# A change to a kernel

A Trainium2 kernel in raw Bass. Each change is traced through the code before it is run; then its result is given, and at the end why.

## The inputs

From the reference program:

~~~python
D_MODEL = 1024
BATCH = 1
SEQ = 128
DEPTH = 1
DEC_BATCH = 1
DEC_SEQ = 512
PAST_LEN = 256
GRID_W = 64
N_HEADS = 8
HEAD_DIM = 64
V_HEAD_DIM = 2 * HEAD_DIM
Q_WIDTH = N_HEADS * 2 * HEAD_DIM
ATTN_WIDTH = N_HEADS * V_HEAD_DIM
ROPE_AXIS_DIM = HEAD_DIM // 2
ROPE_BASE = 10000.0
Q_BLOCK = 128
CHUNK = 128
GMLP_WIDTH = D_MODEL
N_GMLP_GROUPS = 8
GMLP_GROUP_DIM = GMLP_WIDTH // N_GMLP_GROUPS
N_EXPERTS = 16
EC_CAPACITY_FACTOR = 2
D_EXPERT = 2048
IN_WIDTH = 2 * Q_WIDTH + ATTN_WIDTH + 2 * GMLP_WIDTH + 2 * D_MODEL
EPS = 1e-6
kernel_name = "hybrid_diffattn_gmlp_ecmoe_prefix_step"
_drawn_inputs = setup_inputs
def setup_inputs(seed: int = 0) -> dict:
    key = jax.random.key(seed)
    ks = jax.random.split(key, 32)
    f32 = jnp.float32
    nrm = lambda k, shape, s: jax.random.normal(k, shape, f32) * s
    D = D_MODEL
    return {
        'x_prompt': nrm(ks[0], (BATCH, SEQ, D), 1.0),
        'x_sample': nrm(ks[1], (DEC_BATCH, DEC_SEQ, D), 1.0),
        'cache_k': nrm(ks[2], (DEC_BATCH, DEPTH, PAST_LEN, N_HEADS, 2, HEAD_DIM), 1.0),
        'cache_v': nrm(ks[3], (DEC_BATCH, DEPTH, PAST_LEN, N_HEADS, V_HEAD_DIM), 1.0),
        'c': nrm(ks[4], (DEC_BATCH, D), 1.0),
        'c_ctx': nrm(ks[5], (D,), 1.0),
        'w_ada': nrm(ks[6], (DEPTH, D, 6 * D), D ** -0.5),
        'b_ada': nrm(ks[7], (DEPTH, 6 * D), 0.02),
        'norm1_g': 1.0 + nrm(ks[8], (DEPTH, D), 0.02),
        'norm2_g': 1.0 + nrm(ks[9], (DEPTH, D), 0.02),
        'w_in': nrm(ks[10], (DEPTH, D, IN_WIDTH), D ** -0.5),
        'q_norm_g': 1.0 + nrm(ks[11], (DEPTH, HEAD_DIM), 0.02),
        'k_norm_g': 1.0 + nrm(ks[12], (DEPTH, HEAD_DIM), 0.02),
        'lambda_q1': nrm(ks[13], (DEPTH, HEAD_DIM), 0.1),
        'lambda_k1': nrm(ks[14], (DEPTH, HEAD_DIM), 0.1),
        'lambda_q2': nrm(ks[15], (DEPTH, HEAD_DIM), 0.1),
        'lambda_k2': nrm(ks[16], (DEPTH, HEAD_DIM), 0.1),
        'subln_g': 1.0 + nrm(ks[17], (DEPTH, V_HEAD_DIM), 0.02),
        'gmlp_ln_g': 1.0 + nrm(ks[18], (DEPTH, GMLP_WIDTH), 0.02),
        'gmlp_ln_b': nrm(ks[19], (DEPTH, GMLP_WIDTH), 0.02),
        'w_spatial': nrm(ks[20], (DEPTH, N_GMLP_GROUPS, CHUNK, CHUNK), CHUNK ** -0.5),
        'b_spatial': 1.0 + nrm(ks[21], (DEPTH, N_GMLP_GROUPS, CHUNK), 0.02),
        'w_out': nrm(ks[22], (DEPTH, D, D), D ** -0.5),
        'w_router': nrm(ks[23], (DEPTH, D, N_EXPERTS), D ** -0.5),
        'w_gate_e': nrm(ks[24], (DEPTH, N_EXPERTS, D, D_EXPERT), D ** -0.5),
        'w_up_e': nrm(ks[25], (DEPTH, N_EXPERTS, D, D_EXPERT), D ** -0.5),
        'w_down_e': nrm(ks[26], (DEPTH, N_EXPERTS, D_EXPERT, D), D_EXPERT ** -0.5),
    }
def setup_inputs(seed=0):
    import zlib
    import numpy as np
    out = dict(_drawn_inputs(seed))
    spreads = {}
    factors = {'norm1_g': 3.367,
     'norm2_g': 2.952,
     'q_norm_g': 8.0,
     'k_norm_g': 3.112,
     'lambda_q1': 4.781,
     'lambda_k1': 5.044,
     'lambda_q2': 4.768,
     'lambda_k2': 4.994,
     'subln_g': 3.882,
     'gmlp_ln_g': 5.567,
     'gmlp_ln_b': 5.296,
     'b_spatial': 4.607}
    for name, (base, spread) in spreads.items():
        noise = np.random.default_rng([zlib.crc32(name.encode()), seed]).standard_normal(out[name].shape)
        drawn = base * np.exp(spread * noise) if base else spread * noise
        out[name] = __import__('jax').numpy.asarray(drawn.astype(out[name].dtype))
    for name, factor in factors.items():
        out[name] = (out[name] * factor).astype(out[name].dtype)
    return out
~~~

## The kernel

This version passes the check below. Parts that the changes do not touch are left out, as marked.

~~~python
from contextlib import ExitStack
import numpy as np
import concourse.bass as bass
from concourse import mybir
F32 = mybir.dt.float32
F32R = mybir.dt.float32r
U32 = mybir.dt.uint32
ALU = mybir.AluOpType
ACT = mybir.ActivationFunctionType
AX = mybir.AxisListType
P = 128
D = 1024
KT = D // P
LAT = 512
CTX = 128
NL = LAT // P
NT = NL + CTX // P
TOK = LAT + CTX
# ... lines 19 to 23 left out
G = 8
E = 16
FE = 2048
CAP_L = 2 * LAT // E
CAP_C = 2 * CTX // E
# ... lines 29 to 32 left out
CW = 512
# ... lines 34 to 56 left out
RAW_SLOT = [OWN_SLOT[n] if n in OWN_SLOT else (n - 2 if n > NRAW else n) % NRAW if n < 2 * FIRST_K else n % NRAW if n < 2 * FIRST_B else n % 2 for n in range(PRE)]
NOWN = 8
RAW_BEFORE = [RAW_SLOT.count(s) for s in range(NRAWE + NOWN)]
def raw_before(n):
    before = [m for m in range(n) if RAW_SLOT[m] == RAW_SLOT[n]]
# ... lines 62 to 67 left out
SPLIT = [n for n in range(PRE) if BLOCKS[n // 2][0] != "ada"]
SPLIT_AT = {n: i for i, n in enumerate(SPLIT)}
# ... lines 70 to 73 left out
def split_before(n):
    before = [m for m in SPLIT[:SPLIT_AT[n]] if split_slot(m) == split_slot(n)]
# ... lines 76 to 84 left out
PIECES = piece_plan()
PIECE_AT = {(a, i): n for n, (a, i, _) in enumerate(PIECES)}
RING = 6
# ... lines 88 to 95 left out
    return sum(1 for p in PIECES[:n] if p[2] == who)
# ... lines 97 to 105 left out
    return sum(1 for m in range(n + 1) if stores_of(m) == 0)
# ... lines 107 to 117 left out
def unit_groups(u):
    h, t = u // NT, u % NT
    own = groups_a(u - 2) if u >= 2 else []
    qk = [group_qk(h + 1, t - 1)] if 1 <= t <= GROUPS_QK and h + 1 < H else []
    return own, qk
TRANSPOSED = [group_qk(0, g) for g in range(GROUPS_QK)]
# ... lines 124 to 130 left out
    return sum(1 for p in TRANSPOSED[:n] if p[0] == what)
# ... lines 132 to 142 left out
ES = 16
STRIP = 32
COLS_X = CAP_L + STRIP
PARTS_X = COLS_X // STRIP
QUARTER = D // 4
PARTS = (2, 0, 1)
# ... lines 149 to 177 stand in the diff
GROUP = [range(NL), range(NL, NT)]
def pieces_of(step):
    if step[0] in "WX":
# ... lines 181 to 189 stand in the diff
    row = np.repeat(np.arange(LAT // GRID_W, dtype=np.float32), GRID_W)[:, None] * inv
    col = np.tile(np.arange(GRID_W, dtype=np.float32), LAT // GRID_W)[:, None] * inv
    ang = np.concatenate([row, row, col, col], axis=-1).astype(np.float32)
# ... lines 193 to 206 left out
    return {"rope": rope.reshape(P, -1), "ident": ident, "hilo": hilo, "pick": pick.reshape(P, -1), "quarter": quarter}
def trunk_program(nc, A, O_y, O_ys, O_k, O_v):
    def scratch(name, shape):
        return nc.dram_tensor(name, shape, F32, kind="Internal").ap()
    q_d, k_d, v_d = (scratch(n, [TOK, D]) for n in ("q_scr", "k_scr", "v_scr"))
    xn_d = scratch("xn_scr", [TOK, D])
    gate_d = scratch("gate_scr", [2, 2, D])
    w_ada = A["w_ada"].rearrange("z k n -> (z k) n")
    w_in = A["w_in"].rearrange("z k n -> (z k) n")
    w_out = A["w_out"].rearrange("z k n -> (z k) n")
    w_gate = A["w_gate_e"].rearrange("z e (k p) n -> (z e) p k n", p=P)
    w_up = A["w_up_e"].rearrange("z e (k p) n -> (z e) p k n", p=P)
    w_down = A["w_down_e"].rearrange("z e (k p a) n -> (z e) p k (a n)", p=P, a=2)
# ... lines 220 to 224 left out
    out_v = O_v.rearrange("b z p h d -> p (b z h d)")
    y_l = O_ys.rearrange("b (t p) d -> p (b t) d", p=P)
    y_c = O_y.rearrange("b p d -> p b d")
    y_half = O_ys.rearrange("b t (s c) -> (b t s) c", c=CW)
    y_quarter = O_y.rearrange("b t (s c) -> (b t s) c", c=CW // 2)
    xn_quarter = xn_d.rearrange("t (s c) -> (t s) c", c=QUARTER)
    def tiles(d):
        return d.rearrange("(t p) n -> p t n", p=P)
    def chunk_source(n):
        kind, j = BLOCKS[n // 2]
        w = {"ada": w_ada, "wo": w_out}.get(kind, w_in)
        c = (COLUMN.get(kind, 0) + j) * CW
# ... lines 237 to 241 left out
    def expert_buffer(i):
        return raw_slot(EXPERT_SLOT[i % NEX]).rearrange("p a n -> p (a n)")
# ... lines 244 to 252 left out
        return nc.alloc_sbuf_tensor_at(name, list(shape), dt, offset=o)
# ... lines 254 to 257 left out
    MID = at[0]
# ... lines 259 to 274 left out
    KEEP = at[0]
# ... lines 276 to 287 left out
    WORK = at[0]
# ... lines 289 to 336 left out
    m_hi = place("m_hi", [P, NT, KT, P], F32R, offset=MID)
    m_lo = place("m_lo", [P, NT, KT, P], F32R, offset=MID + 4 * KT * TOK)
    x2 = place("x2", [P, NT, D], offset=WORK)
    xw = place("xw", [P, 2 * CW], offset=WORK + 4 * NT * D)
    p_sq = place("p_sq", [P, D], offset=WORK + 4 * NT * D + 4 * D)
    xn = [place(f"xn{i}", [P, D], offset=WORK + 8 * NT * D + 4 * D * i) for i in range(2)]
    gate1 = place("gate1", [P, 2, D], offset=KEEP)
    h2T = [place(f"h2T{i}", [P, KT, P], offset=WORK + 4 * NT * D + 12 * D + 4 * D * i) for i in range(2)]
# ... lines 345 to 362 left out
    idx_fx = place("idx_fx", [E, CAP_C])
    idx_sx = place("idx_sx", [E, 4, STRIP])
# ... lines 365 to 368 left out
    amp_x = place("amp_x", [P, KT, COLS_X])
    shift_x = place("shift_x", [P, KT, COLS_X])
# ... lines 371 to 374 left out
    xm = place("xm", [P, KT, COLS_X])
    assert at[0] <= LOW
    at[0] = KEEP
    xe = place("xe", [P, KT, COLS_X])
# ... lines 379 to 381 left out
    idx_g = [place(f"idx_g{g}", [P, E], U32) for g in range(PARTS_X)]
    idx_l = place("idx_l", [P, E], U32)
    idx_c = [place(f"idx_c{i}", [CAP_C, E], U32) for i in range(4)]
# ... lines 385 to 387 left out
    xg = place("xg", [P, PARTS_X, QUARTER], offset=WORK)
    xt = place("xt", [P, PARTS_X, KT, STRIP], offset=WORK + 4 * COLS_X * KT)
# ... lines 390 to 393 left out
    def bank(i):
        return bank_all[:, i, :]
    with ctx:
        def sem(name):
            return ctx.enter_context(nc.semaphore(name))
        def sems(names):
            return [sem(n) for n in names.split()]
        raw_in = [sem(f"raw_in{i}") for i in range(NRAWE + NOWN)]
        hi_done, lo_done, chunk_read = sems("hi_done lo_done chunk_read")
# ... lines 403 to 411 left out
        tab_ready, wspT_done, wspT_ready = sems("tab_ready wspT_done wspT_ready")
        sq_free, rstd_ready, swp_ready, qk_ready = sems("sq_free rstd_ready swp_ready qk_ready")
        qk_out = [sem(f"qk_out{i}") for i in range(2)]
        stage_out = [sem(f"stage_out{i}") for i in range(NSTAGE)]
        stage_mul, zn_pre, zn_ready = sems("stage_mul zn_pre zn_ready")
        qk_in, v_in = sem("qk_in"), [sem(f"v_in{i}") for i in range(2)]
        half_done, gate_out, gate_mul = sems("half_done gate_out gate_mul")
        tr_done, qk_hi = sems("tr_done qk_hi")
        tr_emptied = {"qk": sem("qk_lo"), "a": sem("aT_ready")}
        sc_done, max_done, exp_done = ([sem(f"{n}{i}") for i in range(2)] for n in ("sc_done", "max_done", "exp_done"))
        a_done, pv_done, o_ready, osq_ready, og_ready = sems("a_done pv_done o_ready osq_ready og_ready")
# ... lines 423 to 433 stand in the diff
        block = ctx.enter_context(nc.Block(no_gpsimd_drain=True))
        def qk_parts(h, first, ps):
# ... lines 436 to 453 left out
        def expert_loaded(e, i):
            slot = EXPERT_SLOT[i % NEX]
            return raw_in[slot], e * (16 * EC // NEX) + 16 * (RAW_BEFORE[slot] + i // NEX + 1)
        def wait_emptied(eng, step):
            who, count = emptied_piece2(P2.index(step))
            eng.wait_ge(p2_out[who], count)
        @block.sync
        def _(sp):
# ... lines 462 to 518 left out
            for i in range(2):
                sp.dma_start(gate1[:, i, :], gate_d[i, 0:1, :].broadcast_to([P, D])).then_inc(gate1_in, 16)
            for t in range(NT):
                sp.wait_ge(merged, t + 1)
                sp.dma_start(x2[:, t, :], x_l[:, t, :] if t < NL else x_c[:, 0, :]).then_inc(x2_in[t], 16)
                if t == 0:
                    load(PRE - 1)
                if t == 1:
                    load_expert(0)
# ... lines 528 to 544 stand in the diff
                sp.dma_start(gate2_l[CAP_L * i:CAP_L * i + CAP_L, :], gate_d[0, 1:2, CW * i:CW * i + CW].broadcast_to([CAP_L, CW])).then_inc(gate2_in, 16)
            for i in range(4):
                c = slice(CW // 2 * i, CW // 2 * i + CW // 2)
                sp.dma_start(gate2_c[STRIP * i:STRIP * i + STRIP, :], gate_d[1, 1:2, c].broadcast_to([STRIP, CW // 2])).then_inc(gate2_in, 16)
# ... lines 549 to 563 left out
        def _(act):
            def hi(n):
                act.wait_ge(raw_in[RAW_SLOT[n]], raw_count(n))
                before = split_before(n)
# ... lines 568 to 637 left out
            def copy_out(want):
                while seen[0] < want:
                    n = seen[0]
                    what, which, first, k = TRANSPOSED[n]
# ... lines 642 to 731 left out
            for u in range(NU):
                own, qk = unit_groups(u)
# ... lines 734 to 762 left out
            for what, t, *half in STEPS:
                if what == "T":
# ... lines 765 to 771 stand in the diff
                elif what == "H":
# ... lines 773 to 777 left out
                elif what == "N":
                    half = half[0]
                    if half == 0:
                        act.wait_ge(x2_first, t + 1)
# ... lines 782 to 788 left out
                elif what == "S":
# ... lines 790 to 793 left out
                    nc.scalar.activation(xn[p % 2][:, :].rearrange("p (q k i) -> p k q i", q=4, k=KT), x2[:, t, :].rearrange("p (k q i) -> p k q i", q=4, k=KT),
                                         ACT.Copy, scale=rstd[:, t:t + 1]).then_inc(xn2_ready, 1)
                elif what == "D":
                    act.wait_ge(p2_done, P2.index(("W", ORDER[-1], 1)) + 1)
                    for out, src in ((amp_x, amp2[:, :, :]), (shift_x, mcol[:, 2, :, :])):
                        nc.scalar.activation(out[:, :, 0:CAP_L], src[:, :, 0:1].broadcast_to([P, KT, CAP_L]), ACT.Copy).then_inc(ampx_ready, 1)
                        nc.scalar.activation(out[:, :, CAP_L:COLS_X], src[:, :, 1:2].broadcast_to([P, KT, STRIP]), ACT.Copy).then_inc(ampx_ready, 1)
                elif what == "X":
                    half = half[0]
                    n = P2.index((what, t, half))
# ... lines 804 to 810 stand in the diff
                    act.wait_ge(lgb_ready, PLACE[t] + 1)
                    nc.scalar.activation(lg[:, g, :], lg[:, g, :], ACT.Exp, bias=rst[:, g, 0:1], scale=1.0,
                                         accum_out=rst[:, g, 1:2]).then_inc(lge_ready, 1)
            wait_emptied(act, P2[-1])
            def expert(e):
                act.wait_ge(chunk_read, e * EC + KT)
                for part in PARTS:
                    nc.scalar.activation(sg[:, part, :], bank(part), ACT.Silu).then_inc(sg_ready, 1)
# ... lines 819 to 822 left out
        def _(dve):
# ... lines 824 to 901 left out
            def qk_low(n):
                what, which, first, _ = TRANSPOSED[n]
# ... lines 904 to 1074 left out
            for u in range(NU):
                own, qk = unit_groups(u)
# ... lines 1077 to 1101 left out
            def again(a):
                return a.unsqueeze(1).broadcast_to([2 * E, 2, CAP_L])
# ... lines 1104 to 1110 stand in the diff
                    link(nc.vector.memset(idx_sx[:, :, :], 0.0))
                    nc.vector.tensor_copy(cst[:, :, :].rearrange("p c e -> p (c e)"), piece2(("C", t, 0))[:, 0:2 * E]).then_inc(p2_emptied, 1)
# ... lines 1113 to 1127 left out
                elif what == "T":
                    for half in range(2):
                        ps = piece2((what, t, half))
                        dve.wait_ge(mhi_ready, 2 * t + half + 1)
                        c = slice(4 * half, 4 * half + 4)
# ... lines 1133 to 1150 stand in the diff
                    if half[0] == 0:
                        link(nc.vector.tensor_scalar(part, newton[:, 8 + t:9 + t], 1.0 / D, EPS, ALU.mult, ALU.add))
                    else:
                        nc.vector.tensor_scalar(var[:, t:t + 1], newton[:, 16 + t:17 + t], 1.0 / D, part, ALU.mult, ALU.add).then_inc(var_ready, 1)
                elif what == "R":
                    finish_rsqrt(1, t, (rstd2_ready, PLACE[t] + 1))
                elif what == "L":
                    g = LG_PLACE[t]
                    nc.vector.scalar_tensor_tensor(out=lg[:, g, :], in0=piece2((what, t, 0))[:, 0:E], scalar=rstd[:, t:t + 1], in1=cst[:, int(t == NL), :],
                                                   op0=ALU.mult, op1=ALU.add).then_inc(p2_emptied, 1)
# ... lines 1161 to 1176 left out
                elif what == "K":
# ... lines 1178 to 1186 left out
                    elif latent:
                        nc.vector.tensor_copy(gate_l[:, CAP_L:], gate_l[:, 0:CAP_L])
                        nc.vector.tensor_copy(twice(gate_r), again(gate_l[:, 0:CAP_L][:, ::-1])).then_inc(top_ready, 1)
# ... lines 1190 to 1192 left out
                    else:
                        link(found)
                        link(nc.vector.tensor_copy(idx_fx[:, :], idx_ux[:, :]))
                        for i in range(4):
                            nc.vector.tensor_copy(gate_sx[:, i, 0:CAP_C], gate_x[:, :])
                            last = nc.vector.tensor_scalar(idx_sx[:, i, 0:CAP_C], idx_fx[:, :], float(LAT), None, ALU.add)
                        last.then_inc(idx_ready, 1)
                elif what == "J" and t == 0:
                    ps = piece2((what, t, 0))
                    gate_a, gate_b = ps[:, 0:E], ps[:, 3 * E:4 * E]
# ... lines 1203 to 1205 left out
                    nc.vector.tensor_tensor(gate_l2[:, :], gate_a, older[:, :], ALU.max).then_inc(p2_emptied, 1)
                    wait_emptied(dve, (what, t, 0))
                elif what == "J":
# ... lines 1209 to 1212 left out
                    nc.vector.tensor_tensor(older[:, :], chosen[:, :], others[:, :], ALU.add).then_inc(older_ready, 1)
                    dve.wait_ge(older_ready, 1)
                    for i in range(2):
                        rows = slice(CAP_L * i, CAP_L * i + CAP_L)
                        last = nc.vector.tensor_scalar(idx_l[rows, :], older[rows, :], 2.0, float(i), ALU.mult, ALU.add)
                    last.then_inc(p2_emptied, 1)
                elif what == "F":
                    ps = piece2(("F", 0, 0))
                    dve.wait_ge(quarter_in, 16)
                    nc.vector.tensor_scalar(idx_g[2][:, :], ps[:, 0:E], 4.0, quarter[:, 0:1], ALU.mult, ALU.add).then_inc(idxg_ready, 1)
                    for i in range(4):
                        nc.vector.tensor_scalar(idx_c[i][:, :], ps[0:CAP_C, 0:E], 4.0, float(i - 4 * LAT), ALU.mult, ALU.add)
                    nc.vector.tensor_copy(gate_c4[:, :], ps[:, E:2 * E]).then_inc(p2_emptied, 1)
                elif what == "G":
                    ps = piece2(("G", 0, 0))
                    nc.vector.tensor_scalar(idx_g[0][:, :], ps[:, 0:E], 4.0, quarter[:, 0:1], ALU.mult, ALU.add).then_inc(idxg_ready, 1)
                    nc.vector.tensor_scalar(idx_g[1][:, :], ps[:, E:2 * E], 4.0, quarter[:, 0:1], ALU.mult, ALU.add).then_inc(p2_emptied, 1)
# ... lines 1230 to 1246 stand in the diff
                else:
                    dve.wait_ge(chunk_read, e * EC + EC)
                if first:
# ... lines 1250 to 1253 left out
                nc.vector.scalar_tensor_tensor(out=yeg_c[:, :], in0=bank(7)[:, 0:CW // 2], scalar=col(gate_c4, e), in1=gate2_c[:, :],
                                               op0=ALU.mult, op1=ALU.mult).then_inc(yeg_ready, 1)
                if last:
# ... lines 1257 to 1265 stand in the diff
                        dve.wait_ge(up_done, e * 2 + (n + 1))
                    else:
                        dve.wait_ge(chunk_read, e * EC + ES)
                    dve.wait_ge(sg_ready, e * 3 + (n + 1))
                    in_turn = lambda a: a.rearrange("p (f j a) -> p f a j", j=STRIP, a=2)
                    nc.vector.tensor_tensor(hid[:, part, :].rearrange("p (f a j) -> p f a j", j=STRIP, a=2), in_turn(bank(3 + part)),
                                            in_turn(sg[:, part, :]), ALU.mult).then_inc(hid_ready, 1)
                    if n != 1:
                        dve.wait_ge(hid_ready, e * 3 + (n + 1))
                        parts = slice(2, 3) if part == 2 else slice(0, 2)
                        nc.vector.transpose(hT[:, parts, :, :].rearrange("p a f t -> p (a f t)"),
# ... lines 1277 to 1283 stand in the diff
                expert(e, False, False)
            expert(E - 1, False, True)
        @block.gpsimd
        def _(pool):
# ... lines 1288 to 1324 left out
            for b in range(4, FIRST_B):
# ... lines 1326 to 1341 left out
                if kind == "v":
                    for t in range(NT):
                        if j == 1:
                            pool.wait_ge(zn_pre, t + 1)
                            nc.gpsimd.tensor_tensor(ob[:, t, :], ob[:, t, :], ln_b[:, :], ALU.add).then_inc(zn_ready, 1)
# ... lines 1347 to 1352 left out
            nc.gpsimd.memset(ones[:, :], 1.0).then_inc(ones_ready, 1)
            for u in range(NU):
                h, t = u // NT, u % NT
# ... lines 1356 to 1365 stand in the diff
                if e >= 1:
                    pool.wait_ge(yc_added, 64 * e)
                for i in range(4):
                    pool.indirect_dma_start(y_quarter, bass.IndirectOffsetOnAxis(ap=idx_c[i][:, e:e + 1], axis=0),
                                            yeg_c[STRIP * i:STRIP * i + CAP_C, :], None, compute_op=ALU.add).then_inc(yc_added, 16)
# ... lines 1371 to 1373 left out
                pool.indirect_dma_start(y_half, bass.IndirectOffsetOnAxis(ap=idx_l[:, e:e + 1], axis=0), yeg_l[:, :], None,
                                        compute_op=ALU.add).then_inc(yl_added, 16)
            pool.wait_ge(merged, NT)
# ... lines 1377 to 1391 stand in the diff
        @block.tensor
        def _(pe):
            def split3(ps, hi, lo, wh, wl, first, last):
# ... lines 1395 to 1397 left out
            def piece(n):
# ... lines 1399 to 1403 left out
                elif n > K_PIECES[-1] + 2:
                    who = PIECES[n - RING][2]
# ... lines 1406 to 1443 left out
            def meanwhile(count, b):
                for _ in range(count):
                    nc.tensor.transpose(bank(b)[:, 0:P], ident[:, :], ident[:, :])
# ... lines 1447 to 1499 left out
            def transposes(want):
                while done[0] < want:
                    n = done[0]
                    what, which, first, k = TRANSPOSED[n]
# ... lines 1504 to 1608 left out
            for u in range(NU):
                own, qk = unit_groups(u)
# ... lines 1611 to 1623 left out
            weigh(NU - 2)
            weigh(NU - 1)
# ... lines 1626 to 1634 stand in the diff
                last.then_inc(p2_done, 1)
            def output_part(step, first, last_k):
                _, t, j = step
# ... lines 1638 to 1644 stand in the diff
                        wait_emptied(pe, ("T", t, kk // CK))
                    if t == (ORDER[0] if j else 0) and k == 0:
                        pe.wait_ge(lo_done, SPLIT_AT[n] + 1)
                    last = split3(ps, m_hi[:, t, kk, :], m_lo[:, t, kk, :], w_hi[:, split_slot(n), k, :],
                                  w_lo[:, split_slot(n), k, :], kk == 0, kk == KT - 1)
                if last_k == KT:
# ... lines 1651 to 1658 stand in the diff
                    pe.wait_ge(merged, t + 1)
                    for half in range(2):
                        ps = piece2((what, t, half))
# ... lines 1662 to 1678 left out
                elif what == "L":
# ... lines 1680 to 1682 left out
                    for k in range(KT):
                        if k % 4 == 0:
                            wait_emptied(pe, ("X", t, k // 4))
                        last = nc.tensor.matmul(ps[:, 0:E], h2T[PLACE[t] % 2][:, k, :], w_rs[:, int(t == NL), k, :], start=(k == 0), stop=(k == KT - 1))
                    finished((what, t, 0), last)
                elif what == "C":
                    pe.wait_ge(ones_ready, 1)
                    pe.wait_ge(wrs_ready, 1)
                    ps = piece2((what, t, 0))
# ... lines 1692 to 1698 stand in the diff
                            last = nc.tensor.transpose(ps[0:2 * E, i * P:(i + 1) * P], lg[:, 2 * i:2 * i + 2, :].rearrange("p a e -> p (a e)"), ident[:, :])
                    else:
# ... lines 1701 to 1706 stand in the diff
                    nc.tensor.transpose(ps[:, 0:2 * E], a[:, :], ident[0:2 * E, 0:2 * E])
                    last = nc.tensor.transpose(ps[:, 2 * E:4 * E], b[:, :], ident[0:2 * E, 0:2 * E])
# ... lines 1709 to 1715 left out
                elif what == "G":
                    pe.wait_ge(spread_ready, 2)
                    pe.wait_ge(older_ready, 1)
                    ps = piece2((what, t, 0))
# ... lines 1720 to 1728 stand in the diff
                return done
            def strip(b, i, width):
                return bank(b)[STRIP * i:STRIP * i + STRIP, 0:width]
            def hidden_part(b, part, k, w):
                squares = w.rearrange("p (f s j) -> p s f j", s=4, j=2 * STRIP)
                return in_strips(lambda i: strip(b + part, i, CW).rearrange("p (f j) -> p f j", j=2 * STRIP),
                                 lambda i: xe[:, k, STRIP * part:STRIP * part + STRIP], lambda i: squares[:, i], k == 0, k == KT - 1)
# ... lines 1736 to 1738 left out
            def down_latent(f, w):
                return in_strips(lambda i: strip(6, i, CW), lambda i: hT[:, i % 2, f, :],
# ... lines 1741 to 1750 stand in the diff
                    w = expert_buffer(i)
                    for n, part in enumerate(PARTS):
                        last = hidden_part(3 * (i // KT), part, i % KT, w)
                        if i == ES - 1 and n < 2:
                            last.then_inc(up_done, 1)
                    last.then_inc(chunk_read, 1)
# ... lines 1757 to 1799 left out
~~~

## The check

Each version is built for the chip and then run in the instruction-level simulator with its race detector on. The run must end, and the outputs must be finite and agree with the reference within bounds. A version can fail by a data race, a semaphore race, a deadlock, NaN or inf, wrong values, a read of memory that it has not written, or a refusal by the build. The simulator fills memory that was never written with NaN and refuses most reads of bytes that still belong to an earlier tile.

## Change 1, to the kernel above

~~~diff
--- before.py
+++ after.py
@@ -149,29 +149,28 @@
 AHEAD = 6
 EXPERT_SLOT = [2, 0, 1] + [NRAWE + i for i in range(4, 8)] + list(range(NRAW, NRAWE)) + [NRAWE + 2, NRAWE + 3]
 NEX = len(EXPERT_SLOT)
-ORDER = [NL] + list(range(NL))
+ORDER = list(range(NT))
 PLACE = {t: p for p, t in enumerate(ORDER)}
 def second_halves():
     first = ORDER[0]
     steps = [("C", 0), ("N", first, 0), ("W", first, 1), ("X", first, 0), ("X", ORDER[1], 0), ("N", first, 1), ("R", first)]
-    for p in range(1, NT):
+    for p in range(1, NL):
         t, before = ORDER[p], ORDER[p - 1]
-        steps += [("X", before, 1)]
-        steps += {2: [("A", 1)], 3: [("F", 0)]}.get(p, [])
-        steps += [("S", before), ("N", t, 0)]
-        steps += [("W", t, 1), ("L", before), ("N", t, 1)]
-        if p < NT - 1:
+        steps += [("X", before, 1), ("S", before), ("N", t, 0), ("W", t, 1), ("L", before), ("N", t, 1)]
+        if p < NL - 1:
             steps += [("P", before), ("R", t), ("X", ORDER[p + 1], 0)]
-        steps += {1: [("U", 1)], 2: [("K", CAP_L // 8), ("K", CAP_L // 8 + 1)]}.get(p, [])
-    last = ORDER[-1]
-    return steps + [("X", last, 1), ("R", last), ("P", before), ("L", last), ("P", last), ("U", 0), ("A", 0), ("S", last), ("D", 0)] \
-        + [("K", i) for i in range(CAP_L // 8)] + [("J", 0), ("J", 1), ("G", 0)]
+    last = ORDER[NL - 1]
+    return steps + [("X", last, 1), ("R", last), ("P", before), ("L", last), ("P", last), ("U", 0), ("A", 0), ("S", last)]
+def context_behind():
+    steps = [("W", NL, 0), ("W", NL, 1), ("D", 0)] + [("K", i) for i in range(CAP_L // 8)] + [("J", 0), ("J", 1), ("G", 0)]
+    steps += [("V", 0), ("V", 1), ("N", NL, 0), ("X", NL, 0), ("N", NL, 1), ("X", NL, 1), ("R", NL), ("S", NL), ("L", NL), ("P", NL)]
+    return steps + [("E", 0), ("U", 1), ("A", 1), ("K", CAP_L // 8), ("K", CAP_L // 8 + 1), ("F", 0), ("E", 1)]
 STEPS = [("M", 0), ("T", 0), ("O", 0), ("Q", 0), ("B", 0), ("Q", 1), ("M", 1), ("W", 0, 0), ("T", 1), ("H", 0), ("M", 2), ("T", 2), ("M", 3), ("W", 1, 0), ("T", 3), ("M", 4),
-         ("W", 2, 0), ("T", 4), ("B", 1), ("W", 3, 0), ("B", 2), ("W", 4, 0)] + second_halves()
-BEFORE = {("T", 2): ("W", 1, 0), ("T", 3): ("W", 2, 0), ("T", 4): ("W", 3, 0)}
-BEFORE.update({("X", ORDER[p - 1], 1): ("W", ORDER[p], 1) for p in range(1, NT)})
+         ("W", 2, 0), ("T", 4), ("B", 1), ("W", 3, 0), ("B", 2)] + second_halves() + context_behind()
+BEFORE = {("T", 2): ("W", 1, 0), ("T", 3): ("W", 2, 0), ("T", 4): ("W", 3, 0), ("A", 0): ("W", NL, 0)}
+BEFORE.update({("X", ORDER[p - 1], 1): ("W", ORDER[p], 1) for p in range(1, NL)})
 SQUARES = [step[1:] for step in STEPS if step[0] == "N"]
-MEANWHILE = [32, 8]
+MEANWHILE = {"J": 16, "E": 8}
 EARLY_TILES = 1
 ROUTER_UNIT = 5
 LG_PLACE = [0, 2, 1, 3, 4]
@@ -181,9 +180,17 @@
         return [step]
     return [(step[0], step[1], i) for i in range({"C": 1, "T": 2, "L": 1, "A": 1, "J": 1, "F": 1, "G": 1}.get(step[0], 0))]
 P2 = [p for step in STEPS for p in pieces_of(step)]
+P2_BANK = {("L", NL, 0): 5, ("A", 1, 0): 6, ("F", 0, 0): 7}
+def bank2(n):
+    return P2_BANK.get(P2[n], n % RING)
+def before_on_bank2(n):
+    before = [p for m, p in enumerate(P2[:n]) if bank2(m) == bank2(n)]
+    return before[-1] if before else None
+def emptier(p):
+    return "act" if p[0] == "X" else "context" if p[0] == "W" and p[1] == NL else "dve"
 def emptied_piece2(n):
-    act = P2[n][0] == "X"
-    return "act" if act else "dve", sum(1 for p in P2[:n + 1] if (p[0] == "X") == act)
+    who = emptier(P2[n])
+    return who, sum(1 for p in P2[:n + 1] if emptier(p) == who)
 def constants():
     half = HD // 4
     inv = np.float32(10000.0) ** (-np.arange(half, dtype=np.float32) / np.float32(half))
@@ -423,11 +430,12 @@
         merged, mhi_ready, gate1_in, x2_first, x2_ready, x2_sq, xn2_ready, x2_out = sems("merged mhi_ready gate1_in x2_first x2_ready x2_sq xn2_ready x2_out")
         xn_out = [sem(f"xn_out{i}") for i in range(2)]
         x2_in = [sem(f"x2_in{t}") for t in range(NT)]
-        p2_done, p2_emptied, p2_out_act, rstd2_ready, wrs_ready, ones_ready = sems("p2_done p2_emptied p2_out_act rstd2_ready wrs_ready ones_ready")
-        p2_out = {"dve": p2_emptied, "act": p2_out_act}
+        p2_done, p2_emptied, p2_out_act, p2_out_context, rstd2_ready, wrs_ready, ones_ready = sems("p2_done p2_emptied p2_out_act p2_out_context rstd2_ready wrs_ready ones_ready")
+        p2_out = {"dve": p2_emptied, "act": p2_out_act, "context": p2_out_context}
         lgb_ready, lge_ready, aff_ready, top_ready, idx_ready, idxg_ready = sems("lgb_ready lge_ready aff_ready top_ready idx_ready idxg_ready")
         ampx_ready, xg_in, xt_done, xm_done = sems("ampx_ready xg_in xt_done xm_done")
         quarter_in, older_ready, spread_ready = sems("quarter_in older_ready spread_ready")
+        xtc_done, xmc_done, xec_ready, x2c_out = sems("xtc_done xmc_done xec_ready x2c_out")
         xe_ready, sg_ready, up_done, hid_ready, ht_ready = sems("xe_ready sg_ready up_done hid_ready ht_ready")
         yeg_ready, gate2_in = sems("yeg_ready gate2_in")
         context_done, latent_done, yl_added, yc_added = sems("context_done latent_done yl_added yc_added")
@@ -528,17 +536,22 @@
             for i in (1, 2):
                 sp.wait_ge(lo_done, SPLIT_AT[PRE - 3 + i] + 1)
                 load_expert(i)
-            sp.wait_ge(p2_done, P2.index(("W", NT - 1, 0)) + 1)
+            def store_tile(t):
+                p = PLACE[t]
+                sp.wait_ge(x2_ready, p + 1)
+                sp.dma_start(y_l[:, t, :] if t < NL else y_c[:, 0, :], x2[:, t, :]).then_inc(x2_out if t < NL else x2c_out, 16)
+                sp.wait_ge(xn2_ready, p + 1)
+                sp.dma_start(xn_d[t * P:(t + 1) * P, :], xn[p % 2][:, :]).then_inc(xn_out[p % 2], 16)
+            for t in range(NL):
+                store_tile(t)
+            sp.wait_ge(p2_done, P2.index(("W", NL, 0)) + 1)
             for i in range(3, 7):
                 load_expert(i)
-            for p, t in enumerate(ORDER):
-                sp.wait_ge(x2_ready, p + 1)
-                sp.dma_start(y_l[:, t, :] if t < NL else y_c[:, 0, :], x2[:, t, :]).then_inc(x2_out, 16)
-                sp.wait_ge(xn2_ready, p + 1)
-                sp.dma_start(xn_d[t * P:(t + 1) * P, :], xn[p % 2][:, :]).then_inc(xn_out[p % 2], 16)
+            sp.wait_ge(p2_done, P2.index(("W", NL, 1)) + 1)
             for i in range(7, 10):
                 load_expert(i)
-            sp.wait_ge(xg_in, 16 * PARTS_X)
+            store_tile(NL)
+            sp.wait_ge(xg_in, 16 * (PARTS_X - 1))
             for i in range(10, NEX):
                 load_expert(i)
             for i in range(2):
@@ -765,7 +778,7 @@
                     for half in range(2):
                         n = P2.index(("T", t, half))
                         act.wait_ge(p2_done, n + 1)
-                        nc.scalar.activation(m_hi[:, t, 4 * half:4 * half + 4, :], bank(n % RING).rearrange("p (k t) -> p k t", k=4),
+                        nc.scalar.activation(m_hi[:, t, 4 * half:4 * half + 4, :], bank(bank2(n)).rearrange("p (k t) -> p k t", k=4),
                                              ACT.Copy).then_inc(mhi_ready, 1)
                 elif what == "Q" and t == 0:
                     take_rsqrt(H * (NT - EARLY_TILES), H * EARLY_TILES)
@@ -804,7 +817,7 @@
                     act.wait_ge(p2_done, n + 1)
                     if PLACE[t] >= 2 and half == 0:
                         act.wait_ge(p2_done, P2.index(("L", ORDER[PLACE[t] - 2], 0)) + 1)
-                    nc.scalar.activation(h2T[PLACE[t] % 2][:, 4 * half:4 * half + 4, :], bank(n % RING).rearrange("p (k t) -> p k t", k=4),
+                    nc.scalar.activation(h2T[PLACE[t] % 2][:, 4 * half:4 * half + 4, :], bank(bank2(n)).rearrange("p (k t) -> p k t", k=4),
                                          ACT.Copy).then_inc(p2_out_act, 1)
                 elif what == "P":
                     g = LG_PLACE[t]
@@ -1104,7 +1117,38 @@
             def piece2(step):
                 n = P2.index(step)
                 dve.wait_ge(p2_done, n + 1)
-                return bank(n % RING)
+                return bank(bank2(n))
+            def output_half(t, half):
+                if t == 0 and half == 0:
+                    dve.wait_ge(gate1_in, 32)
+                dve.wait_ge(x2_in[t], 16)
+                ps = piece2(("W", t, half))
+                c = slice(half * CW, (half + 1) * CW)
+                s = (t + half) % 2
+                own = xw[:, s * CW:s * CW + CW]
+                nc.vector.tensor_tensor(own, ps, gate1[:, int(t == NL), c], ALU.mult).then_inc(p2_emptied if t < NL else p2_out_context, 1)
+                wait_emptied(dve, ("W", t, half))
+                nc.vector.tensor_tensor(x2[:, t, c], x2[:, t, c], own, ALU.add).then_inc((x2_first, x2_ready)[half], 1)
+            def tokens_modulated(e, half, groups):
+                if half == 0:
+                    dve.wait_ge(xg_in, e * (16 * PARTS_X) + 16 * groups[-1] + 16)
+                c = slice(half * 4 * STRIP, (half + 1) * 4 * STRIP)
+                k = slice(4 * half, 4 * half + 4)
+                g, own = slice(groups[0], groups[-1] + 1), slice(STRIP * groups[0], STRIP * groups[-1] + STRIP)
+                nc.vector.transpose(xt[:, g, k, :].rearrange("p g k t -> p g (k t)"), xg[:, g, c]).then_inc(xt_done, 1)
+                dve.wait_ge(xt_done, e * 2 + (half + 1))
+                parts = lambda a: a[:, k, own].rearrange("p k (g t) -> p k g t", t=STRIP)
+                nc.vector.tensor_tensor(parts(xm), xt[:, g, k, :].rearrange("p g k t -> p k g t"), parts(amp_x), ALU.mult).then_inc(xm_done, 1)
+                dve.wait_ge(xm_done, e * 2 + (half + 1))
+                nc.vector.tensor_tensor(xe[:, k, own], xm[:, k, own], shift_x[:, k, own], ALU.add).then_inc(xe_ready, 1)
+            def first_context_modulated():
+                g, own = PARTS_X - 1, slice(CAP_L, COLS_X)
+                dve.wait_ge(xg_in, 16 * PARTS_X)
+                nc.vector.transpose(xt[:, g, :, :].rearrange("p k t -> p (k t)"), xg[:, g, :]).then_inc(xtc_done, 1)
+                dve.wait_ge(xtc_done, 1)
+                nc.vector.tensor_tensor(xm[:, :, own], xt[:, g, :, :], amp_x[:, :, own], ALU.mult).then_inc(xmc_done, 1)
+                dve.wait_ge(xmc_done, 1)
+                nc.vector.tensor_tensor(xe[:, :, own], xm[:, :, own], shift_x[:, :, own], ALU.add).then_inc(xec_ready, 1)
             for what, t, *half in STEPS:
                 if what == "C":
                     nc.vector.memset(gate_sx[:, :, :], 0.0)
@@ -1133,18 +1177,16 @@
                         nc.vector.tensor_tensor(m_lo[:, t, c, :], ps.rearrange("p (k t) -> p k t", k=4), m_hi[:, t, c, :],
                                                 ALU.subtract).then_inc(p2_emptied, 1)
                 elif what == "W":
-                    step = (what, t, *half)
-                    half = half[0]
-                    if t == 0 and half == 0:
-                        dve.wait_ge(gate1_in, 32)
-                    dve.wait_ge(x2_in[t], 16)
-                    ps = piece2(step)
-                    c = slice(half * CW, (half + 1) * CW)
-                    s = (t + half) % 2
-                    own = xw[:, s * CW:s * CW + CW]
-                    nc.vector.tensor_tensor(own, ps, gate1[:, int(t == NL), c], ALU.mult).then_inc(p2_emptied, 1)
-                    wait_emptied(dve, step)
-                    last = nc.vector.tensor_tensor(x2[:, t, c], x2[:, t, c], own, ALU.add).then_inc((x2_first, x2_ready)[half], 1)
+                    if t < NL:
+                        output_half(t, half[0])
+                elif what == "V":
+                    output_half(NL, t)
+                elif what == "E" and t == 0:
+                    dve.wait_ge(ampx_ready, 4)
+                    for half in range(2):
+                        tokens_modulated(0, half, range(PARTS_X - 1))
+                elif what == "E":
+                    first_context_modulated()
                 elif what == "N":
                     dve.wait_ge(x2_sq, SQUARES.index((t, half[0])) + 1)
                     part = newton[:, 24 + t:25 + t]
@@ -1230,17 +1272,6 @@
             wait_emptied(dve, P2[-1])
             def col(a, x):
                 return a[:, x:x + 1] if isinstance(x, int) else a[:, bass.ds(x, 1)]
-            def tokens_modulated(e, half):
-                if half == 0:
-                    dve.wait_ge(xg_in, e * (16 * PARTS_X) + 16 * PARTS_X)
-                c = slice(half * 4 * STRIP, (half + 1) * 4 * STRIP)
-                k = slice(4 * half, 4 * half + 4)
-                nc.vector.transpose(xt[:, :, k, :].rearrange("p g k t -> p g (k t)"), xg[:, :, c]).then_inc(xt_done, 1)
-                dve.wait_ge(xt_done, e * 2 + (half + 1))
-                parts = lambda a: a[:, k, :].rearrange("p k (g t) -> p k g t", t=STRIP)
-                nc.vector.tensor_tensor(parts(xm), xt[:, :, k, :].rearrange("p g k t -> p k g t"), parts(amp_x), ALU.mult).then_inc(xm_done, 1)
-                dve.wait_ge(xm_done, e * 2 + (half + 1))
-                nc.vector.tensor_tensor(xe[:, k, :], xm[:, k, :], shift_x[:, k, :], ALU.add).then_inc(xe_ready, 1)
             def gated_output(e, first, last):
                 if last:
                     dve.wait_ge(context_done, 1)
@@ -1257,9 +1288,6 @@
                     dve.wait_ge(latent_done, 1)
                 nc.vector.scalar_tensor_tensor(out=yeg_l[:, :], in0=bank(6), scalar=col(gate_l2, e), in1=gate2_l[:, :],
                                                op0=ALU.mult, op1=ALU.mult).then_inc(yeg_ready, 1)
-            dve.wait_ge(ampx_ready, 4)
-            for half in range(2):
-                tokens_modulated(0, half)
             def expert(e, first, last):
                 for n, part in enumerate(PARTS):
                     if n < 2:
@@ -1277,7 +1305,7 @@
                                             hid[:, parts, :].rearrange("p a n -> p (a n)")).then_inc(ht_ready, 1)
                 if not last:
                     for half in range(2):
-                        tokens_modulated(e + 1, half)
+                        tokens_modulated(e + 1, half, range(PARTS_X))
                 gated_output(e, first, last)
             expert(0, True, False)
             with dve.Fori(1, E - 1) as e:
@@ -1356,10 +1384,12 @@
                 pool.wait_ge(o_ready, u + 1)
                 w = o_t[:, t, h * P:(h + 1) * P]
                 nc.gpsimd.tensor_tensor(w, w, g_sub[:, :], ALU.mult).then_inc(og_ready, 1)
-            def gather(e):
+            def gather(e, groups):
                 if e >= 1:
                     pool.wait_ge(xt_done, 2 * e)
-                for g in range(PARTS_X):
+                if e == 1:
+                    pool.wait_ge(xtc_done, 1)
+                for g in groups:
                     pool.indirect_dma_start(xg[:, g, :], None, xn_quarter, bass.IndirectOffsetOnAxis(ap=idx_g[g][:, e:e + 1], axis=0)).then_inc(xg_in, 16)
             def scatter(e):
                 pool.wait_ge(yeg_ready, 2 * e + 1)
@@ -1377,15 +1407,20 @@
             for g in range(2):
                 nc.gpsimd.tensor_copy(spread[:, g, :].rearrange("p (q t) -> p q t", q=4),
                                       ident[:, STRIP * g:STRIP * g + STRIP].unsqueeze(1).broadcast_to([P, 4, STRIP])).then_inc(spread_ready, 1)
-            pool.wait_ge(xn_out[0], 16 * 3)
-            pool.wait_ge(xn_out[1], 16 * 2)
-            pool.wait_ge(x2_out, 16 * NT)
+            for i in range(2):
+                pool.wait_ge(xn_out[i], 16 * (NL // 2))
+            pool.wait_ge(x2_out, 16 * NL)
+            pool.wait_ge(idxg_ready, 1)
+            wait_emptied(pool, ("G", 0, 0))
+            gather(0, range(PARTS_X - 1))
+            pool.wait_ge(xn_out[PLACE[NL] % 2], 16 * (NL // 2 + 1))
+            pool.wait_ge(x2c_out, 16)
             pool.wait_ge(idxg_ready, 2)
-            wait_emptied(pool, P2[-1])
-            gather(0)
+            wait_emptied(pool, ("F", 0, 0))
+            gather(0, range(PARTS_X - 1, PARTS_X))
             for e in range(E):
                 if e + 1 < E:
-                    gather(e + 1)
+                    gather(e + 1, range(PARTS_X))
                 scatter(e)
             pool.wait_ge(yl_added, 16 * E)
             pool.wait_ge(yc_added, 64 * E)
@@ -1626,9 +1661,10 @@
             made = [0]
             def piece2(step):
                 n = P2.index(step)
-                if n >= RING:
-                    wait_emptied(pe, P2[n - RING])
-                return bank(n % RING)
+                before = before_on_bank2(n)
+                if before is not None:
+                    wait_emptied(pe, before)
+                return bank(bank2(n))
             def finished(step, last):
                 assert P2[made[0]] == step, (made[0], step)
                 made[0] += 1
@@ -1638,7 +1674,7 @@
                 b = FIRST_WO + j
                 if first == 0:
                     piece2(step)
-                ps = bank(P2.index(step) % RING)
+                ps = bank(bank2(P2.index(step)))
                 for kk in range(first, last_k):
                     n, k = 2 * b + kk // CK, kk % CK
                     if j == 0 and k == 0:
@@ -1651,8 +1687,8 @@
                     finished(step, last)
             for s in range(2):
                 pe.wait_ge(exp_done[s], NU)
-            for what, t, *half in STEPS:
-                step = (what, t, *half)
+            def stage_step(step):
+                what, t, *half = step
                 if step in BEFORE:
                     output_part(BEFORE[step], 0, CK)
                 if what == "T":
@@ -1692,7 +1728,7 @@
                     last = nc.tensor.matmul(ps[:, 0:2 * E], ones[:, :], cpart[:, :, :].rearrange("p c e -> p (c e)"), start=True, stop=True)
                     finished((what, t, 0), last)
                 elif what == "A":
-                    pe.wait_ge(aff_ready, 1 if t else 2)
+                    pe.wait_ge(aff_ready, t + 1)
                     ps = piece2((what, t, 0))
                     if t == 0:
                         for i in range(2):
@@ -1701,6 +1737,8 @@
                         last = nc.tensor.transpose(ps[0:E, 0:P], lg[:, NL, :], ident[:, :])
                     finished((what, t, 0), last)
                 elif what == "J":
+                    if t == 0:
+                        meanwhile(MEANWHILE["J"], 7)
                     pe.wait_ge(top_ready, t + 1)
                     ps = piece2((what, t, 0))
                     a, b = ((gate_l, gate_r), (idx_fl, idx_rl))[t]
@@ -1720,9 +1758,13 @@
                     for g in range(2):
                         last = nc.tensor.matmul(ps[:, g * E:(g + 1) * E], spread[:, g, :], older[:, :], start=True, stop=True)
                     finished((what, t, 0), last)
-            meanwhile(MEANWHILE[0], 7)
-            wait_emptied(pe, P2[-1])
-            meanwhile(MEANWHILE[1], 5)
+            late = [("A", 1), ("F", 0)]
+            for step in STEPS:
+                if step not in late:
+                    stage_step(step)
+            meanwhile(MEANWHILE["E"], 7)
+            for step in (("X", NL, 1), ("W", NL, 1), ("G", 0, 0)):
+                wait_emptied(pe, step)
             def in_strips(out, left, right, first, last):
                 for i in range(4):
                     done = nc.tensor.matmul(out(i), left(i), right(i), start=first, stop=last)
@@ -1741,10 +1783,24 @@
                                  lambda i: w[:, CW * (i // 2):CW * (i // 2) + CW], f == 0, f == FE // P - 1)
             def down_rows(f):
                 return expert_buffer(ES + f // 2)[:, D * (f % 2):D * (f % 2) + D]
+            def first_gate():
+                for i in range(KT):
+                    if i in (0, 4):
+                        pe.wait_ge(xe_ready, i // 4 + 1)
+                    if i == 1:
+                        stage_step(("A", 1))
+                    if i == 4:
+                        stage_step(("F", 0))
+                    pe.wait_ge(*expert_loaded(0, i))
+                    for part in range(2):
+                        hidden_part(0, part, i, expert_buffer(i))
+                pe.wait_ge(xec_ready, 1)
+                for i in range(KT):
+                    hidden_part(0, 2, i, expert_buffer(i)).then_inc(chunk_read, 1)
             def expert(e, first, last_e):
-                for i in range(ES):
-                    if first and i in (0, 4):
-                        pe.wait_ge(xe_ready, i // 4 + 1)
+                if first:
+                    first_gate()
+                for i in range(KT if first else 0, ES):
                     if not first and i == 0:
                         pe.wait_ge(xe_ready, e * 2 + 2)
                     pe.wait_ge(*expert_loaded(e, i))
~~~

### Trace

1. The diff, in order.
- `ORDER` becomes 0..4, so the context tile (NL = 4) is last. `second_halves` covers tiles 0..3, and `context_behind` adds W(4,·), D, latent K/J/G, V, N/X/R/S/L/P of tile 4, E, U1, A1, two K, F, E1. `BEFORE` and `MEANWHILE` follow.
- `P2_BANK`, `bank2`, `before_on_bank2`, `emptier` alter the bank map and the release counts.
- New semaphores: `p2_out_context`, `xtc_done`, `xmc_done`, `xec_ready`, `x2c_out`.
- SP stores four latent tiles first and the context tile after loads 3..9. The `xg_in` wait falls to 16·2.
- ACT uses `bank2`.
- DVE gains V (`output_half`) and E (`tokens_modulated` on groups 0,1 and `first_context_modulated`).
- Pool splits `gather(0)`.
- PE delays A1 and F0 into `first_gate`, and moves the dummy transposes.

2. The list `P2` by hand. Entries 0..13 are T and W first halves (0 T00, 1 T01, 2 W00, ... 13 W30). Then 14 C, 15 W01, 16 X00, 17 X10, 18 X01, 19 W11, 20 L0, 21 X20, 22 X11, 23 W21, 24 L1, 25 X30, 26 X21, 27 W31, 28 L2, 29 X31, 30 L3, 31 A0, 32 W40, 33 W41, 34 J0, 35 J1, 36 G, 37 X40, 38 X41, 39 L4, 40 A1, 41 F.
Late banks: A0 1, W40 2, W41 3, J0 4, J1 5, G 0, X40 1, X41 2, then L4 5, A1 6, F 7 by table. Does PE make them in this order? `finished` asserts it. The late pair is exactly 40 and 41, issued at i = 1 and i = 4 of `first_gate`. The assert holds.

3. Bank reuse. `piece2` waits for `before_on_bank2`: G on bank 0 waits for L3, X40 on bank 1 for A0, X41 on bank 2 for W40 ("context" count 1), L4 on bank 5 for J1. The early half of W40, issued at A0, takes bank 2 after X21 (26) is emptied. A1 and F have no earlier piece on 6 and 7. The dummy transposes in bank 7 are TensorE writes with no printed reader, ahead of F on the same queue, and the Trainium skill says matmuls complete in program order. Bank order closes on the printed lines.

4. Release counts. Do out-of-line W40/W41 releases spoil the `p2_emptied` count? They go to `p2_out_context`, and `emptier` excludes them from "dve". DVE's other releases come in step order: A0, J0, J1, G, L4, A1, F. V0 then V1 give context counts 1 and 2, matching `emptied_piece2`. This closes.

5. Deadlock walk. DVE skips W(4,·) and goes to K, J, G. PE makes W40 and W41 without awaiting V, then J0 on `top_ready` 1, J1 on 2, G. DVE then runs V0 and V1, raising `x2_first` and `x2_ready` to 5. ACT's N and PE's X for tile 4 follow. ACT's D waits only for W41. DVE's E0 waits for `xg_in` 32; Pool needs `x2_out` 64, `xn_out` 32 each, `idxg_ready` 1 and G emptied, all earlier than E0. PE in `first_gate` waits for `xe_ready` 1, from E0.
A1 needs `aff_ready` 2, now `t + 1`, and U1 precedes A1 on DVE. F follows the two context K. E1 needs `xg_in` 48, and Pool's third gather awaits F emptied, which precedes E1. `xec_ready` frees the third gate strip. No printed cycle. The unprinted U branch sets its own exp count; if that were fixed at NT, U0 would stall, and its lines are left out.

6. Semaphore ambiguity on `xg_in`. Could the third gather help meet 32? It is issued after `wait_emptied(pool, ("F", 0, 0))`, and F on DVE follows E0, which already waited for 32. So groups 0 and 1 have landed before its increments exist. SP's wait for 32 gains the same order. For e = 1, `gather` awaits `xt_done` 2 and `xtc_done` 1, so nothing is added before E1 passes 48; the next wait is 1·48 + 48 = 96. `xn_out[0]` 32 against the third store: tile 4's store follows the reuse of `xn[0]`, whose guard is in left-out ACT lines. The split `x2c_out` keeps `x2_out` at exactly 64.

7. Memory under the early gather. `xg` is WORK+0..3072 and `xt` WORK+3072..6144, both inside `x2` tiles 0 and 1 (4096 bytes each). Tile 4 of `x2` is at WORK+16384..20480, clear of both. Pool waited for the latent stores, and `xn_out` implies S and the earlier N reads of those tiles. V therefore cannot be hit by the gather. The DVE write of `xt` follows `xg_in`. Closed.

8. `gate1` lies at KEEP..8192 and V0 and V1 read `gate1[:, 1]` at KEEP+4096..8192, now after G wrote `idx_g[0]`, `idx_g[1]` and J1 wrote `idx_l`. `xe` takes KEEP..3072, then three unprinted lines, then `idx_g`. Is `idx_g` inside the context half? The earlier order wrote `idx_g[2]` while the latent half was live but the context half dead, so that order does not exclude it. The deciding placements are left out. `xe` itself touches only the latent half, whose last reader, W31, is far ahead on DVE.

9. `amp_x` and `shift_x` are written at D after W41 is done, so an overlay on `m_hi` would be safe. Expert loads 3..6 await W40, matching the last reader of the first weight half, and 7..9 await W41. Loads 10 and up, and the `gate2` loads after them, now run after 32 on `xg_in` and the issue of tile 4's store, not its landing. An overlay on tile 4 or `xn[0]` might race; the slot addresses are left out. An overlay on latent `x2` tiles 2 and 3 is safe by `x2_out` 64.

10. `first_gate` banks. Strips 0 and 1 write banks 0 and 1 after X41 (hence X40), W41 and G are emptied. Bank 2 waits for `xec_ready`, which follows F on DVE; so banks 5, 6 and 7 (L4, A1, F) are also drained before up-projection and down-projection. The eight `chunk_read` increments now sit on the last strip of each chunk, still one per chunk in order, so ACT's wait for KT = 8 and buffer reuse hold. The start flag is per bank and strip at k = 0, and each strip's accumulation stays in its own bank and quadrant.

11. Operands. E0's `parts(...)` gives [P, 4, 2, 32] on both sides. E1's transpose is [P, 256] to [P, 256], eight 32×32 blocks in each band of 32 partitions, the same mapping as two halves of four. Each chained DVE read has a wait: `xt_done` 1 and 2, `xm_done` 1 and 2, `xtc_done`, `xmc_done`. The DVE read-after-write warning is thus met. Writes to `xe` columns 64..95 are disjoint from PE's concurrent reads of 0..63.

12. Weighing. No printed line fails. The riskiest new access is the gather of groups 0 and 1 over `x2` while tile 4 lives; it is closed by `pool.wait_ge(x2_out, 16 * NL)` and the offsets. The remaining exposure is the unprinted placement of `idx_g` against `gate1`, and of late expert slots, then the U wait. The forecast is a pass with that reserve.

Verdict before the run: it passes the check (chance of passing: 67 in 100).

### Result

The version failed with a data race.

~~~text
RaceCondition: Single-core race (core 0)
READ(quarter_sb_70) without proper synchronization with prior op WRITE(quarter_sb_70) that updates quarter_in to 16, but this READ only waited on quarter_in >= 0. The prior op is SDMA packets on HWDGE queue of Activation (qActDynamicHW) engines 0,1,2,3,4,5,6,7,8,9,10,11,12,13,14,15 (#10 on engine 0).
Prior Instruction I-676 : ACT DMACopy out=[dt.float32@quarter_sb_70_set:[[1, 128], [1, 1]]] in=[dt.float32@in_quarter_set:[[1, 128], [1, 1]]] queue=qActDynamicHW mode=Copy oob_is_err=True cce_op=AluOpType.bypass single_packet=False ant_dge_precooked=True  update:S[quarter_in]+=16
Current Instruction I-3202 : DVE TensorScalarPtr wait:S[p2_done]>=37 out=[dt.uint32@idx_g0_161_set:[[16, 128], [1, 16]]] in=[dt.float32@banks_set:[[4096, 128], [1, 16]], 4, dt.float32@quarter_sb_70_set:[[1, 128], [1, 1]]] op0=AluOpType.mult reverse0=False op1=AluOpType.add reverse1=False apply_transpose=False is_tensor_scalar_addr=False is_scalar_tensor_tensor=False is_tensor_tensor_scan=False negate_second_output=False  update:S[idxg_ready]++1
~~~

## Trying a fix

No trace step found this. The message names the DVE read of `quarter` in the write of `idx_g[0]`: it carries only `p2_done >= 37`, while `quarter_in >= 0` means that DVE has never waited for the load issued by ACT. `G` is entry 36 of `P2`, hence 37. `dve.wait_ge(quarter_in, 16)` stands only in the `F` branch. Before the change `second_halves` put `("F", 0)` ahead of `("G", 0)`, so the wait covered both. `context_behind` now puts `G` at entry 36 and `F` at 41, so `G` reads first. A repair must place the wait before the first read in the `G` branch. This keeps the early latent gather, unlike swapping the steps back. At the other printed reads, `gate1` keeps its wait in `W(0, 0)` and `ampx_ready` is awaited at `E(0)`, so neither slips.

~~~diff
--- before.py
+++ after.py
@@ -1268,4 +1268,5 @@
                 elif what == "G":
                     ps = piece2(("G", 0, 0))
+                    dve.wait_ge(quarter_in, 16)
                     nc.vector.tensor_scalar(idx_g[0][:, :], ps[:, 0:E], 4.0, quarter[:, 0:1], ALU.mult, ALU.add).then_inc(idxg_ready, 1)
                     nc.vector.tensor_scalar(idx_g[1][:, :], ps[:, E:2 * E], 4.0, quarter[:, 0:1], ALU.mult, ALU.add).then_inc(p2_emptied, 1)
~~~

The load raises `quarter_in` to 16 once, and both `G` reads follow the new wait in DVE order. `F` keeps its wait, which is then already met. No count moves, and the load does not appear to depend on DVE's `G`, so a deadlock is unlikely. The risk is a fault hidden behind this one: left-out placements may put `idx_g` on the context half of `gate1`, which `V` reads afterwards, or late expert slots on `x2` tile 4. A pass is still likelier. Chance of passing: 77 in 100.

The patched version passed the check.

The pass confirms that the wait on `quarter_in` was all that this check lacked; the patched version was not run on a chip. The patch cures the fault, since both reads in `G` now follow the landed load. It gives up no overlap and no part of the change. The wait left in `F` is already met when DVE reaches it, so it is redundant. The overlays that the forecast feared rested on left-out placements, and none failed in this run.

## Why change 1 failed

The deciding rule comes from the Trainium skill's DMA page: only the full semaphore increment shows that a DMA's data has landed. Before the change nothing in `G` itself protected its reads. They relied on `F` coming earlier in the same DVE stream.

A chip has the same missing order, and a late table would give wrong gather rows. Whether a chip would ever read stale bytes here is unclear; that was not run.

The trace in hindsight. No step visited the wait on `quarter_in`. Step 5 put K, J and G before F, but used that order only to look for deadlock. Step 11 looked for waits on the chained reads of the E branches and did not turn to `G`, which reads a DMA-loaded operand too. Step 12 is where the trace is false: it says that no printed line fails and puts the remaining exposure in left-out placements and the U wait, but the printed reads of `quarter` in `G` had no wait before them. The printed F and G branches, one with the wait and one without, together with the new `STEPS`, were enough to show the fault before the run.

Step 7 treated the early gather by its place in SBUF. Its source `xn_quarter` spans all of `xn_d`, while `store_tile(NL)` writes rows 512 to 639 with no printed wait that orders it against that gather. Groups 0 and 1 should name latent rows, so the bytes need not meet. The patched version kept this arrangement and passed.

Step 8 left open whether `idx_g` lies on `gate1`, and step 9 where the late expert slots lie. The patched version moved neither and passed.

To carry over. When steps on one engine are reordered, list each wait that stands in only one branch and check that every other access that relies on it, in any branch, still comes after it or gets a wait of its own.
